# A change to a kernel

A Trainium2 kernel in raw Bass. Each change is traced through the code before it is run; then its result is given, and at the end why.

## The inputs

From the reference program:

~~~python
D_MODEL = 1024
BATCH = 1
SEQ = 512
DEPTH = 2
HEAD_DIM = 64
SWA_HEADS = 6
SWA_WIDTH = SWA_HEADS * HEAD_DIM
DILATED_BRANCHES = ((128, 1), (512, 4), (2048, 16))
SWA_BLOCK = 128
S5_CHANNELS = 256
S5_GROUP = 16
S5_GROUPS = S5_CHANNELS // S5_GROUP
S5_STATE = 64
S5_DT_MIN = 1e-3
S5_DT_MAX = 1e-1
MLA_HEADS = 6
MLA_NOPE = 64
MLA_ROPE = 32
MLA_QK = MLA_NOPE + MLA_ROPE
MLA_V = 64
MLA_WIDTH = MLA_HEADS * MLA_V
MLA_Q_LORA = 256
MLA_KV_LORA = 128
ROPE_THETA = 10000.0
ATTN_BLOCK = 128
D_MIX = SWA_WIDTH + S5_CHANNELS + MLA_WIDTH
IN_SPLITS = (SWA_WIDTH, SWA_WIDTH, SWA_WIDTH, S5_CHANNELS, MLA_Q_LORA, MLA_KV_LORA, MLA_ROPE)
IN_COLS = 3 * SWA_WIDTH + S5_CHANNELS + MLA_Q_LORA + MLA_KV_LORA + MLA_ROPE
T5_BUCKETS = 32
T5_MAX_DISTANCE = 2048
PEER_KEYS = 128
PEER_EXPERTS = PEER_KEYS * PEER_KEYS
PEER_HEADS = 8
PEER_TOPK = 16
PEER_DKEY = 256
PEER_BLOCK = 128
EPS = 1e-6
kernel_name = "hybrid_swa_s5_mla_peer_trunk"
~~~

The reference program's inputs, by name, type and shape:

~~~text
x: float32 [1, 512, 1024]
c: float32 [1, 1024]
w_in: float32 [2, 1024, 1824]
w_out: float32 [2, 1024, 1024]
mix_gain: float32 [2, 1024]
norm1_gain: float32 [2, 1024]
norm2_gain: float32 [2, 1024]
w_ada: float32 [2, 1024, 6144]
b_ada: float32 [2, 6144]
rel_bias: float32 [6, 32]
swa_q_gain: float32 [2, 64]
swa_k_gain: float32 [2, 64]
mla_q_lora_gain: float32 [2, 256]
mla_kv_lora_gain: float32 [2, 128]
w_uq: float32 [2, 256, 576]
w_ukv: float32 [2, 128, 768]
mla_q_gain: float32 [2, 96]
mla_k_gain: float32 [2, 96]
s5_a_re: float32 [2, 16, 64]
s5_a_im: float32 [2, 16, 64]
s5_b_re: float32 [2, 16, 64, 16]
s5_b_im: float32 [2, 16, 64, 16]
s5_c_re: float32 [2, 16, 16, 64]
s5_c_im: float32 [2, 16, 16, 64]
s5_d: float32 [2, 256]
s5_log_dt: float32 [2, 16]
w_glu: float32 [2, 256, 256]
b_glu: float32 [2, 256]
peer_wq: float32 [2, 1024, 2048]
peer_subkeys: float32 [2, 8, 2, 128, 128]
peer_u: float32 [2, 16384, 1024]
peer_v: float32 [2, 16384, 1024]
~~~

## The kernel

This version passes the check below. Parts that the changes do not touch are left out, as marked.

~~~python
import math
from contextlib import ExitStack
import numpy as np
import concourse.bass as bass
from concourse import mybir
ALU = mybir.AluOpType
ACT = mybir.ActivationFunctionType
AX = mybir.AxisListType
F32 = mybir.dt.float32
I32 = mybir.dt.int32
U32 = mybir.dt.uint32
P = 128
D = 1024
KD = D // P
S = 512
T = S // P
DEPTH = 2
TILES = DEPTH * T
# ... lines 19 to 21 left out
S5C = 256
GROUPS = 16
STATE = 64
GC = 16
SJ = GROUPS * STATE // P
NOPE = 64
ROPE = 32
HALFR = ROPE // 2
QK = NOPE + ROPE
QLORA = 256
KVLORA = 128
KEYS = 128
EXPERTS = KEYS * KEYS
# ... lines 35 to 40 stand in the diff
DIAGS = 4
HALF = P // 2
EPS = 1e-6
BUCKETS = 32
MAXDIST = 2048
BRANCHES = ((128, 1), (512, 4), (2048, 16))
NEG = -1e30
LOWEST = -3e38
HIGHEST = 3e38
GELU_S = math.sqrt(0.044715)
GELU_T = math.sqrt(2.0 / math.pi)
ROUND = 1.5 * 2.0 ** 23
ROUND13 = 1.5 * 2.0 ** 10
# ... lines 54 to 57 left out
WIDE = 256
CHUNK = KD * WIDE
ADA_W = CHUNK + WIDE
# ... lines 61 to 68 left out
def constants():
# ... lines 70 to 73 left out
    mult = sum(((dist >= 0) & (dist % dil == 0) & (dist <= window)).astype(np.float32)
               for window, dil in BRANCHES)
# ... lines 76 to 93 left out
    pack[:, CP_LIST:CP_LIST + TOPK] = np.arange(TOPK)
# ... lines 95 to 105 left out
        ins.then_inc(sem, 1)
        return n
    def __call__(self, ins, sem=None):
        n = self.mark(ins, sem)
        self.eng.wait_ge(sem or self.own, n)
class Feed:
    def __init__(self, work):
        self.work = work
        self.due = next(work, None)
    def upto(self, step):
        while self.due is not None and self.due <= step:
            self.due = next(self.work, None)
ADA_IN = {0: (0, 1, 2, 4, 3), 1: (5,), T - 1: (0, 1), T: (2, 4, 3), T + 1: (5,)}
# ... lines 119 to 134 stand in the diff
    order = []
    for j in range(TILES):
        ada = [("ada", l, 4 * r + c) for l, r in ada_rows(j) for c in range(4)]
        wi = [("wi", j, i) for i in range(8)]
        if j == 0:
            order += ada[:8] + wi[:1] + ada[8:12] + wi[1:5] + ada[12:13] + wi[5:7] + ada[13:14] + wi[7:] + ada[14:16]
            order += [("glu", j, 0), ("uk", j, 0)] + ada[16:]
        else:
            order += wi + ada + [("glu", j, 0), ("uk", j, 0)]
        order += [("wo", j, i) for i in range(4)] + [("wq", j, i) for i in range(8)]
    return order
def build(nc, a, out):
    outer = ExitStack()
    with outer:
# ... lines 149 to 151 left out
        def place(name, shape, dt=F32, offset=None):
            nonlocal top
            size = -(-4 * math.prod(shape[1:]) // 32) * 32
            if offset is None:
                offset = top
                top += size
            assert offset + size <= CEILING, (name, offset, size)
            return nc.alloc_sbuf_tensor_at(name, shape, dt, offset=offset)
# ... lines 160 to 181 left out
        ADP = place("ADP", [P, WIDE])
        IDX = place("IDX", [P, 2, SLOTS], U32)
        GATE = place("GATE", [P, 2, SLOTS])
        G1C = place("G1C", [P, DEPTH, KD])
        MODC = place("MODC", [P, 2, 2, KD])
        MAG = place("MAG", [P, DEPTH, SJ])
        CAR = place("CAR", [P, 2, SJ])
        V0 = place("V0", [P, 24])
        RS = place("RS", [P, 24])
        NT = place("NT", [P, 24])
        VN = place("VN", [P, 2])
        RN = place("RN", [P, 2])
        NMX = place("NMX", [P, 4])
# ... lines 195 to 201 stand in the diff
        base = top
        ZB = [place(f"ZB{i}", [P, 4, P], offset=base + 2048 * i) for i in range(7)]
        YT, SQ5, G5, YB = (place(s, [P, 2, P], offset=base + 1024 * i) for i, s in enumerate(("YT", "SQ5", "G5", "YB")))
        PB = place("PB", [P, 2, S], offset=base)
        PT = place("PT", [P, 2, S], offset=base + 4096)
        BM = place("BM", [P, 2, S], offset=base + 8192)
        QTS = place("QTS", [P, 3, P], offset=base + 12288)
        SQ = place("SQ", [P, D], offset=base + 14336)
        QTM = place("QTM", [QK, HEADS, P], offset=base + 14336)
        CT = place("CT", [P, 3, P], offset=base + 18432)
        QM = place("QM", [P, HEADS, QK], offset=base + 19968)
        KC = place("KC", [P, HEADS, QK], offset=base + 22272)
        UT = place("UT", [P, 2, P], offset=base + 24576)
        PRJ = place("PRJ", [P, 1184], offset=base + 25600)
        R7 = place("R7", [P, 7, ROPE], offset=base + 30336)
        HM = place("HM", [P, D], offset=base + 31232)
        KR = place("KR", [P, 1, ROPE], offset=base + 35328)
        BRI = place("BRI", [P, 2, SJ, 32], offset=base + 18432)
        BBS = place("BBS", [P, 2, SJ, 32], offset=base + 20480)
        BT = place("BT", [P, SJ, 32], offset=base + 22528)
        S5P = place("S5P", [P, 3, SJ], offset=base + 36608)
        STP = place("STP", [P, P], offset=base + 35456)
        K5 = place("K5", [P, 20, SJ], offset=base + 35968)
        SC = place("SC", [P, 2 * PH, KEYS], offset=base)
        T1 = place("T1", [P, 2 * PH, TOPK], offset=base + 8192)
        I1 = place("I1", [P, 2 * PH, TOPK], U32, offset=base + 9216)
# ... lines 228 to 238 stand in the diff
        sel = nc.alloc_sbuf_tensor_at("sel", [BUCKETS + 2, HEADS + 1], F32, offset=FLOOR + 2560)
        flip = nc.alloc_sbuf_tensor_at("flip", [P, P], F32, offset=FLOOR + 2592)
        wr = nc.alloc_sbuf_tensor_at("wr", [HEADS + 1, TOEP], F32, offset=FLOOR + 3136)
        ccol = nc.alloc_sbuf_tensor_at("ccol", [P, 3, KD], F32, offset=FLOOR + 5696)
        BMr = nc.alloc_sbuf_tensor_at("BMr", [P, HEADS + 1, S], F32, offset=FLOOR + 8192)
        WF = nc.alloc_sbuf_tensor_at("WF", [P, FIRST, ADA_W], F32, offset=FLOOR + 24576)
        PS = outer.enter_context(nc.psum_tensor("PS", [P, 8, 512], F32))
        toep = nc.dram_tensor("toep", (HEADS + 1, TOEP), F32, kind="Internal").ap()
        bmd = nc.dram_tensor("bmd", (HEADS + 1, P, S), F32, kind="Internal").ap()
        xmid = nc.dram_tensor("xmid", (TILES, P, D), F32, kind="Internal").ap()
        xend = nc.dram_tensor("xend", (T, P, D), F32, kind="Internal").ap()
        dve_step, act_step, route_step = sem("dve_step"), sem("act_step"), sem("route_step")
        consts, bias_in, lp_in, s5b_in, gb_in = (sem(s) for s in ("consts", "bias_in", "lp_in", "s5b_in", "gb_in"))
# ... lines 252 to 258 left out
        w_done = sem("w_done")
# ... lines 260 to 263 left out
        u_ev, bu_mm, rotated, prod, y_mm, s5_y, s5_sq, s5_z, s5_th, s5_g, s5_gate, s5_yb = (
            sem(f"s5_{s}") for s in ("u_ev", "bu_mm", "rotated", "prod", "y_mm", "y", "sq", "z", "th", "g", "gate", "yb"))
# ... lines 266 to 272 left out
        q_mm, q_ev, s_ev, s_mm = sem("q_mm"), sem("q_ev"), sem("s_ev"), sem("s_mm")
        g_in, g_exp, idx_done = sem("g_in"), sem("g_exp"), sem("idx_done")
# ... lines 275 to 277 left out
        number = {c: n for n, c in enumerate(order)}
        ada_number = {c: m for m, c in enumerate(x for x in order if x[0] == "ada")}
        first = number[("wi", 1, 0)]
        slot, turn, before, held = [], [], [], {}
        for n in range(len(order)):
            b = n % (2 + FIRST) if n < first else n % 2
            before.append(held.get(b))
            held[b] = n
            slot.append(b)
            turn.append(16 * slot.count(b))
# ... lines 288 to 291 left out
        def sp_program(sp):
            stores = {"xm": 0, "xf": 0}
            def chunk(c):
                kind, j, i = c
                n = number[c]
                if before[n] is not None:
                    sp.wait_ge(w_done, before[n] + 1)
# ... lines 299 to 310 left out
                if kind == "wq":
                    m = PH * j + i
                    if m >= 2:
                        sp.wait_ge(s_mm, m - 1)
                    sp.dma_start(SKT[:, m % 2, :], a["p_sk"][l, :, i * WIDE:(i + 1) * WIDE]).then_inc(sk_in[m % 2], 16)
# ... lines 316 to 352 left out
            for j in range(TILES):
                l, t = divmod(j, T)
                mine = order[number[("wi", j, 0)]:number[("wo", j, 2)]]
                if j == 0:
                    mine = order[6:number[("wo", 0, 2)]]
                for c in mine:
# ... lines 359 to 383 left out
                chunk(("wq", j, 0))
                chunk(("wq", j, 1))
                sp.wait_ge(n2_h, j + 1)
                sp.dma_start(xmid[j], XM[:, :]).then_inc(xm_out, 16)
                for i in range(2, 8):
                    chunk(("wq", j, i))
                if j >= 1:
                    load_f(j - 1)
                if j + 1 < TILES:
                    sp.wait_ge(xm_out, 16 * (j + 1))
                    if j + 1 < T:
                        src = a["x"][0, (j + 1) * P:(j + 2) * P, :]
                    else:
                        sp.wait_ge(xf_out, 16 * (j + 2 - T))
                        src = xend[j + 1 - T]
                    sp.dma_start(XM[:, :], src).then_inc(xm_in, 16)
            store_f(TILES - 2)
            load_f(TILES - 1)
            store_f(TILES - 1)
            sp.wait_ge(xf_out, 16 * TILES)
        def pool_program(pool):
# ... lines 405 to 412 stand in the diff
                if n >= RING:
                    pool.wait_ge(summed, n - RING + 1)
                pool.indirect_dma_start(
                    out=ring[n % RING], out_offset=None, in_=table,
                    in_offset=bass.IndirectOffsetOnAxis(ap=IDX[:, k % 2, s:s + 1], axis=0)).then_inc(ring_in[n % RING], 16)
        def pe_program(pe):
            def ada(chunks, step, bank=4):
                def combine(c):
                    m, r = ada_number[c], c[2] // 4
                    pe.wait_ge(ad_ev, m + 1)
                    if m >= 1:
                        pe.wait_ge(ad_out, m)
                    if r < 2:
# ... lines 426 to 428 left out
                    else:
                        last = pe.matmul(PS[:, bank + 1, 0:WIDE], SEL, ADP[:, :], start=True, stop=True)
                    last.then_inc(ad_mm, 1)
                for i, c in enumerate(chunks):
                    yield step + i // 2
                    n, m = number[c], ada_number[c]
# ... lines 435 to 437 left out
                    for k in range(KD + 1):
                        g = 32 * (k % 4)
                        last = pe.matmul(PS[g:g + 32, bank, 0:WIDE], CBC[:, k, :], weights(n)[:, k * WIDE:(k + 1) * WIDE],
                                         start=(k < 4), stop=(k >= 5), skip_group_check=True)
                    last.then_inc(w_done, 1)
# ... lines 443 to 450 left out
            def tile(j):
                l, t = divmod(j, T)
                kcols = slice(t * P, (t + 1) * P)
                yield at(j, 2)
                pe.wait_ge(n1_h, j + 1)
                pe.wait_ge(q_ev, PH * j) if j else pe.wait_ge(ad_out, 8)
# ... lines 457 to 461 left out
                n = number[("wi", j, 0)]
                pe.wait_ge(w_in[slot[n]], turn[n])
                pe.wait_ge(n1_ev, KD * (j + 1))
                for h in range(2):
                    for k in range(KD):
                        last = pe.matmul(PS[:, 4, h * P:(h + 1) * P],
                                         weights(n)[:, k * WIDE + h * P:k * WIDE + (h + 1) * P], HT[:, k, :],
                                         start=(k == 0), stop=(k == KD - 1))
                last.then_inc(w_done, 1)
# ... lines 471 to 477 left out
                if j >= 1:
                    pe.wait_ge(s_ev, PH * j)
                for h in range(2):
                    for c in range(2):
                        for q in range(4):
                            r = slice(32 * q, 32 * q + 32)
# ... lines 484 to 491 left out
                for i in range(1, 8):
                    yield at(j, 6 + i)
                    n, w = number[("wi", j, i)], PIECES[i][1]
# ... lines 495 to 502 left out
                    last.then_inc(w_done, 1)
# ... lines 504 to 519 left out
                if more:
                    pe.wait_ge(wi_ev, 7 * (j + 1))
                    yield from ada(more, at(j, 13))
# ... lines 523 to 538 left out
                n = number[("glu", j, 0)]
# ... lines 540 to 545 left out
                last.then_inc(w_done, 1)
                yield at(j, 16)
                n = number[("uk", j, 0)]
# ... lines 549 to 560 left out
                last.then_inc(w_done, 1)
# ... lines 562 to 573 left out
                for i, src in enumerate((QM, KC)):
# ... lines 575 to 578 left out
                def logits(i):
# ... lines 580 to 582 left out
                    if i < HEADS:
                        r = slice(i % 2 * HD, i % 2 * HD + HD)
# ... lines 585 to 629 left out
                for i in range(4):
                    yield at(j, 36 + i)
                    n = number[("wo", j, i)]
# ... lines 633 to 639 left out
                    for k in range(KD):
                        last = pe.matmul(PS[:, 6 + i % 2, 0:WIDE], HT[:, k, :], weights(n)[:, k * WIDE:(k + 1) * WIDE],
                                         start=(k == 0), stop=(k == KD - 1))
                    last.then_inc(w_done, 1)
# ... lines 644 to 650 left out
                def score(i):
                    m = PH * j + i
                    pe.wait_ge(q_ev, m + 1)
                    pe.wait_ge(sk_in[m % 2], 16 * (m // 2 + 1))
                    pe.wait_ge(s_ev, m - 1) if i >= 2 else pe.wait_ge(wo_res, 4 * (j + 1))
                    for h in range(2):
                        last = pe.matmul(PS[:, 6 + i % 2, h * P:(h + 1) * P], QP[:, i % 2, h * P:(h + 1) * P],
                                         SKT[:, m % 2, h * P:(h + 1) * P], start=True, stop=True)
                    last.then_inc(s_mm, 1)
                for i in range(PH):
                    yield at(j, 42 + 1.5 * i)
                    m, n = PH * j + i, number[("wq", j, i)]
                    pe.wait_ge(w_in[slot[n]], turn[n])
                    pe.wait_ge(q_ev, m - 1) if i >= 2 else pe.wait_ge(n2_ev, 2 * (j + 1))
                    for h in range(2):
                        for k in range(KD):
                            last = pe.matmul(PS[:, 4 + i % 2, h * P:(h + 1) * P],
                                             weights(n)[:, k * WIDE + h * P:k * WIDE + (h + 1) * P], HT[:, k, :],
                                             start=(k == 0), stop=(k == KD - 1))
                    last.then_inc(w_done, 1)
                    if i >= 1:
                        score(i - 1)
                yield at(j, 42 + 1.5 * PH)
                score(PH - 1)
# ... lines 675 to 682 left out
            def background():
# ... lines 684 to 690 left out
                yield from ada([("ada", 0, i) for i in range(8)], at(0, 0))
                for j in range(TILES):
                    yield from tile(j)
            def pair(k, i):
                m = PAIRS * k + i
# ... lines 696 to 700 left out
                for c in range(2):
                    for q in range(2):
                        row = ring[(n + q) % RING]
                        for r in range(2):
                            half = (r + q) % 2 * HALF
                            mm = pe.matmul(PS[half:half + HALF, 2 * c + r, :],
                                           DIAG[r * HALF:(r + 1) * HALF, (n + q) % DIAGS, :],
                                           row[r * HALF:(r + 1) * HALF, D + c * 512:D + (c + 1) * 512],
                                           start=(i == 0), stop=(i == PAIRS - 1), skip_group_check=True)
                        if c == 1:
                            mm.then_inc(summed, 1)
            def fold_sides(k):
                pe.wait_ge(sides_a, k + 1)
                pe.wait_ge(sides_d, k + 1)
                pe.wait_ge(s_ev, PH * min(k + 2, TILES))
# ... lines 716 to 722 left out
            for k in range(TILES):
                feed.upto(PHASE[k] - 1)
                for i in range(PAIRS):
# ... lines 726 to 729 left out
            fold_sides(TILES - 1)
        def act_program(act):
            link = Link(act, act_step)
            def ada_ev(chunks, step, bank=4):
                for i, c in enumerate(chunks):
                    yield step + i // 2
                    m, l, r, at_ = ada_number[c], c[1], c[2] // 4, c[2] % 4
                    act.wait_ge(w_done, number[c] + 1)
                    if m >= 1:
                        act.wait_ge(ad_mm, m)
                    act.activation(ADP[:, :], PS[:, bank, 0:WIDE], ACT.Copy).then_inc(ad_ev, 1)
# ... lines 741 to 743 left out
                    if r < 2:
                        act.activation(MODC[:, l, r, 2 * at_:2 * at_ + 2], PS[:, bank + 1, 0:4:2], ACT.Copy).then_inc(ad_out, 1)
                    else:
                        act.activation(MOD[:, (2, 4, 3, 5).index(r), at_ * WIDE:(at_ + 1) * WIDE], PS[:, bank + 1, 0:WIDE],
                                       ACT.Copy).then_inc(ad_out, 1)
            def setup(l):
                dt, tmp, w, sn, s2 = (K5[:, i, :] for i in range(5))
                act.wait_ge(s5b_in, 64 * (l + 1))
                act.activation(dt, S5P[:, 2, :], ACT.Exp).then_inc(k_act, 1)
                yield "rates"
                act.wait_ge(k_dve, 3 * l + 1)
                act.activation(MAG[:, l, :], tmp, ACT.Exp).then_inc(k_act, 1)
                act.wait_ge(k_dve, 3 * l + 2)
                act.activation(sn, w, ACT.Sin, scale=TWO_PI).then_inc(k_act, 1)
                act.activation(s2, w, ACT.Sin, scale=TWO_PI / 2).then_inc(k_act, 1)
                yield "turns"
                act.wait_ge(tab_f, l + 1)
                link(act.activation(CS[:, :, :], SN[:, :, :], ACT.Sin, scale=TWO_PI / 2))
                act.activation(SN[:, :, :], SN[:, :, :], ACT.Sin, scale=TWO_PI).then_inc(tab, 1)
# ... lines 763 to 770 stand in the diff
                    act.wait_ge(bw_tp, 2 * l + h + 1)
                    act.activation(BW[:, :, h, :], PS[:, 6 + h, 0:2 * P], ACT.Copy).then_inc(bw_ev, 1)
            def head(j, step):
                l = j // T
                if step == 0:
                    act.wait_ge(xm_in, 16 * (j + 1))
                    if j:
                        act.wait_ge(mx_tp, 2 * j)
                    act.activation(HM[:, :], XM[:, :], ACT.Square, accum_out=VN[:, 0:1]).then_inc(n1_ss, 1)
                elif step == 1:
                    act.wait_ge(n1_rs, j + 1)
                    act.activation(HM[:, :], XM[:, :], ACT.Copy, scale=RN[:, 0:1]).then_inc(n1_h, 1)
                elif step == 2:
                    if j:
                        act.wait_ge(w_done, number[("wq", j - 1, 7)] + 1)
                    act.wait_ge(modc, l + 1)
                    for k in range(KD):
                        if k % 4 == 0:
                            act.wait_ge(n1_tp, 2 * j + k // 4 + 1)
                        act.activation(HT[:, k, :], PS[:, 4 + k // 4, k % 4 * P:(k % 4 + 1) * P], ACT.Identity,
                                       scale=MODC[:, l, 1, k:k + 1], bias=MODC[:, l, 0, k:k + 1]).then_inc(n1_ev, 1)
                elif step == 3:
                    act.wait_ge(w_done, number[("wi", j, 0)] + 1)
                    if j >= 2:
                        act.wait_ge(folded, j - 1)
                    act.activation(UT[:, :, :].rearrange("p h n -> p (h n)"), PS[:, 4, 0:WIDE], ACT.Copy).then_inc(u_ev, 1)
            def tile(j):
# ... lines 798 to 813 stand in the diff
                    bw_evac(0)
                    side = ada_ev([("ada", 0, 4 * r + c) for r in (2, 4, 3) for c in range(4)], 0, 0)
                    next(side)
                    for _ in range(4):
                        next(side)
                for i in range(1, 8):
                    yield at(j, 6 + i)
                    w = PIECES[i][1]
                    act.wait_ge(w_done, number[("wi", j, i)] + 1)
                    if i == 1:
                        dst = PRJ[:, 768:1024]
                    elif i == 2:
                        dst = PRJ[:, 1024:1184]
                    elif i < 6:
                        dst = PRJ[:, (i - 3) * WIDE:(i - 2) * WIDE]
                    else:
                        dst = VS[:, t, (i - 6) * 192:(i - 5) * 192]
                    act.activation(dst, PS[:, 4 + i % 2, 0:w], ACT.Copy).then_inc(wi_ev, 1)
# ... lines 832 to 849 left out
                if more:
                    yield from ada_ev(more, at(j, 13))
# ... lines 852 to 855 left out
                for c, lo, hi in ((12, 768, 1024), (13, 1024, 1152)):
                    act.activation(PRJ[:, lo:hi], PRJ[:, lo:hi], ACT.Copy, scale=RS[:, c:c + 1]).then_inc(cn, 1)
                yield at(j, 14)
                act.wait_ge(cq_tp, j + 1)
                for i in range(3):
                    act.activation(CT[:, i, :], PS[:, 4, i * P:(i + 1) * P], ACT.Copy,
# ... lines 862 to 864 left out
                act.activation(QTS[:, :, :].rearrange("p h n -> p (h n)"), PS[:, 5, 0:384], ACT.Copy,
                               scale=LQ[:, 0:1]).then_inc(swa_ev, 1)
                act.wait_ge(swa_tp, 2 * j + 2)
                act.activation(KTS[:, :, kcols], PS[:, 6, 0:384].rearrange("p (h n) -> p h n", n=P), ACT.Copy,
                               scale=LP[:, LP_SK:LP_SK + 1]).then_inc(swa_ev, 1)
                act.wait_ge(w_done, number[("glu", j, 0)] + 1)
# ... lines 871 to 875 left out
                act.wait_ge(w_done, number[("uk", j, 0)] + 1)
                act.activation(VM[:, t, :], PS[:, 7, 0:384], ACT.Copy).then_inc(v_ev, 1)
# ... lines 878 to 881 left out
                act.activation(HM[:, SWA:SWA + S5C], PS[:, 7, 0:WIDE], ACT.Copy, scale=0.25).then_inc(yb_ev, 1)
# ... lines 883 to 887 left out
                act.activation(QTM[:, :, :].rearrange("p (b h) n -> p b (h n)", b=2), PS[0:QK, 4:6, 0:384], ACT.Copy,
                               scale=LQ[0:QK, 1:2]).then_inc(mla_ev, 1)
                act.wait_ge(mla_tp, 2 * j + 2)
                for b in range(2):
                    ev = act.activation(KTM[:, 3 * b:3 * b + 3, kcols],
                                        PS[0:QK, 6 + b, 0:384].rearrange("p (h n) -> p h n", n=P), ACT.Copy,
# ... lines 894 to 896 left out
                def evac(i):
# ... lines 898 to 901 left out
                    act.activation(PT[:, i % 2, 0:width], PS[:, 6, 0:width], ACT.Copy).then_inc(pev, 1)
# ... lines 903 to 919 left out
                for c, lo, hi in ((0, 0, SWA), (1, SWA, SWA + S5C), (2, SWA + S5C, D)):
                    act.activation(HM[:, lo:hi], HM[:, lo:hi], ACT.Copy, scale=RS[:, c:c + 1]).then_inc(mx_n, 1)
# ... lines 922 to 927 left out
                for k in range(KD):
                    if k % 4 == 0:
                        act.wait_ge(mx_tp, 2 * j + k // 4 + 1)
                    act.activation(HT[:, k, :], PS[:, 4 + k // 4, k % 4 * P:(k % 4 + 1) * P], ACT.Copy,
                                   scale=LP[:, LP_MIX + k:LP_MIX + k + 1]).then_inc(mx_ev, 1)
                yield at(j, 39)
                act.wait_ge(wo_res, 4 * (j + 1))
                act.activation(SQ[:, :], XM[:, :], ACT.Square, accum_out=VN[:, 1:2]).then_inc(n2_ss, 1)
                yield at(j, 41)
                for b in range(2):
                    act.wait_ge(n2_tp, 2 * j + b + 1)
                    act.activation(HT[:, 4 * b:4 * b + 4, :].rearrange("p k n -> p (k n)"), PS[:, 4 + b, :],
                                   ACT.Copy).then_inc(n2_ev, 1)
                def score_ev(i):
# ... lines 942 to 959 stand in the diff
                act.activation(ccol[:, 1, :], ccol[:, 0, :], ACT.Exp, scale=-1.0).then_inc(exp_c, 1)
                tables = setup(0)
                next(tables)
                head(0, 0)
                next(tables)
                next(tables, None)
                head(0, 1)
# ... lines 967 to 974 stand in the diff
                act.wait_ge(dotted, 2 * m + 2)
                act.activation(SQY[:, b, :], Y[:, b, :], ACT.Square, scale=GELU_S / GELU_T).then_inc(squared, 1)
                act.wait_ge(squared, m + 1)
                for q in range(2):
                    th = link.mark(act.activation(TH[:, b, q:q + 1], SQY[:, b, q:q + 1], ACT.Tanh,
                                                  scale=Y[:, b, q:q + 1], bias=Y[:, b, q:q + 1]))
                act.wait_ge(gated, m + 1)
                act.wait_ge(act_step, th)
                for q in range(2):
                    w = link.mark(act.activation(W[:, b, q:q + 1], TH[:, b, q:q + 1], ACT.Identity,
                                                 scale=G[:, b, q:q + 1], bias=G[:, b, q:q + 1]))
                act.wait_ge(act_step, w)
                for q in range(2):
# ... lines 988 to 990 left out
                    act.activation(DIAG[:, n % DIAGS, :], fold[:, :], ACT.Copy, scale=W[:, b, q:q + 1])\
                        .then_inc(diag_in, 1)
            def sides(k):
                act.wait_ge(summed, SLOTS * (k + 1))
                act.activation(SIDES[:, 0, :, :], PS[:, 0:2, :], ACT.Copy).then_inc(sides_a, 1)
            feed = Feed(background())
            feed.upto(-1)
            for k in range(TILES):
                feed.upto(PHASE[k] - 1)
                for i in range(PAIRS):
                    pair(k, i)
                    if k > 0 and i == 0:
                        sides(k - 1)
                    feed.upto(PHASE[k] + i)
# ... lines 1005 to 1011 stand in the diff
                link(dve.tensor_scalar(y.bitcast(I32), t.bitcast(I32), -1.0, float(0x5F3759DF), ALU.mult, ALU.add))
                for i in range(3):
                    link(dve.tensor_tensor(t, y, y, ALU.mult))
                    link(dve.scalar_tensor_tensor(t, t, -0.5, v, ALU.mult, ALU.mult))
                    last = dve.scalar_tensor_tensor(y, t, 1.5, y, ALU.add, ALU.mult)
                    if i < 2:
                        link(last)
                return last
            def once():
                dve.wait_ge(consts, 48)
                dve.wait_ge(exp_c, 1)
                link(dve.tensor_scalar(ccol[:, 1, :], ccol[:, 1, :], 1.0, None, ALU.add))
                link(dve.reciprocal(ccol[:, 2, :], ccol[:, 1, :]))
                link(dve.tensor_tensor(ccol[:, 0, :], ccol[:, 0, :], ccol[:, 2, :], ALU.mult))
                link(dve.tensor_copy(CBC[:, 0:KD, :], ccol[:, 0, :].unsqueeze(2).to_broadcast([P, KD, 32])))
                dve.tensor_copy(CBC[:, KD, :], CPK[:, CP_E0:CP_E0 + 1].to_broadcast([P, 32])).then_inc(cbc_in, 1)
# ... lines 1028 to 1040 left out
            def ada(chunks, step, bank=4):
                for i, c in enumerate(chunks):
                    m, l, r, at_ = ada_number[c], c[1], c[2] // 4, c[2] % 4
                    if r == 4:
                        yield step + i // 2
                        row = MOD[:, 1, at_ * WIDE:(at_ + 1) * WIDE]
                        dve.wait_ge(gb_in, 16 * (l + 1))
                        dve.wait_ge(ad_mm, m + 1)
                        link(dve.scalar_tensor_tensor(row, PS[:, bank + 1, 0:WIDE], 1.0, row, ALU.add, ALU.mult), ad_out)
                    else:
                        link.count["ad_out"] = m + 1
                    if (r, at_) == (1, 3):
                        yield step + i // 2
# ... lines 1054 to 1062 left out
            def setup(l):
# ... lines 1064 to 1077 left out
                stp = STP[:, :].unsqueeze(1).to_broadcast([P, SJ, P])
                link(dve.tensor_tensor(SN[:, :, :], stp, whi.unsqueeze(2).to_broadcast([P, SJ, P]), ALU.mult))
                link(dve.tensor_scalar(CS[:, :, :], SN[:, :, :], ROUND, ROUND, ALU.add, ALU.subtract))
                link(dve.tensor_tensor(SN[:, :, :], SN[:, :, :], CS[:, :, :], ALU.subtract))
                yield "phase"
                link(dve.tensor_tensor(CS[:, :, :], stp, wlo.unsqueeze(2).to_broadcast([P, SJ, P]), ALU.mult))
# ... lines 1084 to 1107 left out
                crb = cr.unsqueeze(2).to_broadcast([P, SJ, 32])
                cib = ci.unsqueeze(2).to_broadcast([P, SJ, 32])
# ... lines 1110 to 1121 left out
            def tile(j):
# ... lines 1123 to 1147 left out
                for h in range(2):
# ... lines 1149 to 1151 left out
                    for o, z, part in ((zr, z0, 0), (zi, z1, 1)):
                        for q in range(4):
                            jj = 4 * h + q
                            first = CAR[:, part, jj:jj + 1] if t else 0.0
                            done = link.mark(dve.tensor_tensor_scan(
                                o[:, q, :], MAG[:, l, jj:jj + 1].to_broadcast([P, P]), z[:, q, :], first, ALU.mult, ALU.add))
# ... lines 1158 to 1187 left out
                if more:
                    yield from ada(more, at(j, 13))
# ... lines 1190 to 1199 left out
                dve.tensor_tensor(x, x, RS[:, 0:12].unsqueeze(2).to_broadcast([P, 12, HD]), ALU.mult).then_inc(swa_n, 1)
# ... lines 1201 to 1216 left out
                link.mark(dve.tensor_tensor(QM[:, :, 0:NOPE], PS[:, 4, 0:384].rearrange("p (h c) -> p h c", c=NOPE),
                                            RS[:, 0:6].unsqueeze(2).to_broadcast([P, HEADS, NOPE]), ALU.mult))
                link.mark(dve.tensor_tensor(R7[:, 0:6, :], PS[:, 5, 0:192].rearrange("p (h c) -> p h c", c=ROPE),
                                            RS[:, 6:12].unsqueeze(2).to_broadcast([P, HEADS, ROPE]), ALU.mult))
                link(dve.tensor_tensor(KC[:, :, 0:NOPE], PS[:, 6, 0:384].rearrange("p (h c) -> p h c", c=NOPE),
                                       RS[:, 12:18].unsqueeze(2).to_broadcast([P, HEADS, NOPE]), ALU.mult))
# ... lines 1223 to 1226 left out
                cb, sb_ = (CPK[:, o + t * HALFR:o + (t + 1) * HALFR].unsqueeze(1).to_broadcast([P, 7, HALFR])
# ... lines 1228 to 1237 left out
                dve.tensor_copy(KC[:, :, NOPE:QK], KR[:, :, :].to_broadcast([P, HEADS, ROPE])).then_inc(mla_n, 1)
                width = (t + 1) * P
                def finish(g):
# ... lines 1241 to 1245 left out
                    dve.tensor_tensor(HM[:, y0:y0 + SWA].rearrange("p (h c) -> p h c", c=HD),
                                      PS[:, 7, 0:384].rearrange("p (h c) -> p h c", c=HD),
                                      RDN[:, 6 * g:6 * g + 6].unsqueeze(2).to_broadcast([P, HEADS, HD]),
# ... lines 1249 to 1272 left out
                for i in range(4):
                    yield at(j, 36 + i)
                    cols = slice(i * WIDE, (i + 1) * WIDE)
                    dve.wait_ge(w_done, number[("wo", j, i)] + 1)
# ... lines 1277 to 1279 left out
                    res = HM[:, cols]
                    link(dve.tensor_tensor(res, PS[:, 6 + i % 2, 0:WIDE], MOD[:, 0, cols], ALU.mult))
                    dve.tensor_tensor(XM[:, cols], XM[:, cols], res, ALU.add).then_inc(wo_res, 1)
                yield at(j, 40)
                h2 = H2[:, j % 2, :]
                dve.wait_ge(n2_ss, j + 1)
                link(dve.tensor_scalar(VN[:, 1:2], VN[:, 1:2], 1.0 / D, EPS, ALU.mult, ALU.add))
                link(rsqrt(VN[:, 1:2], RN[:, 1:2], 1))
                dve.wait_ge(ad_out, ada_done(l, 3))
                dve.wait_ge(wo_res, 4 * (j + 1))
                link(dve.scalar_tensor_tensor(h2, XM[:, :], RN[:, 1:2], MOD[:, 1, :], ALU.mult, ALU.mult))
                dve.tensor_tensor(h2, h2, MOD[:, 2, :], ALU.add).then_inc(n2_h, 1)
                yield from route(j)
# ... lines 1293 to 1299 stand in the diff
                    ins.then_inc(route_step, 1)
                early = j + 1 < TILES
                def next_norm():
                    nonlocal early
                    if early and now >= at(j + 1, 1):
                        early = False
                        norm1(j + 1)
                def top16(values, tops, places):
                    for half in range(2):
                        part = slice(8 * half, 8 * half + 8)
                        step(dve.max(tops[:, part], values))
                        dve.wait_ge(route_step, routed)
                        step(dve.max_index(places[:, part], tops[:, part], values))
                        if half == 0:
# ... lines 1314 to 1366 stand in the diff
                    for side in range(2):
                        top16(SC[:, 2 * h + side, :], T1[:, 2 * h + side, :], I1[:, 2 * h + side, :])
                        now += 0.65
                        yield now
                        next_norm()
                    dve.wait_ge(route_step, routed)
                    step(dve.tensor_tensor(CA[:, :, :], T1[:, 2 * h, :].unsqueeze(2).to_broadcast([P, TOPK, TOPK]),
# ... lines 1374 to 1384 stand in the diff
                    next_norm()
            def background():
                yield at(0, 0)
                once()
                yield from ada([("ada", 0, i) for i in range(8)], at(0, 0))
                for j in range(TILES):
                    yield from tile(j)
# ... lines 1392 to 1397 stand in the diff
                    row = ring[n % RING][:, 0:D]
                    dve.scalar_tensor_tensor(row, row, GELU_T, H2[:, k % 2, :], ALU.mult, ALU.mult,
                                             accum_out=Y[:, b, q:q + 1]).then_inc(dotted, 1)
                dve.wait_ge(dotted, 2 * m + 2)
                dve.tensor_tensor(G[:, b, :], Y[:, b, :], GATE[:, k % 2, 2 * i:2 * i + 2], ALU.mult).then_inc(gated, 1)
            def sides(k):
                dve.wait_ge(summed, SLOTS * (k + 1))
                dve.tensor_copy(SIDES[:, 1, :, :], PS[:, 2:4, :]).then_inc(sides_d, 1)
            def finish(k):
                dve.wait_ge(folded, k + 1)
                dve.wait_ge(xf_in, 16 * (k + 1))
                dve.wait_ge(ad_out, ada_done(k // T, 5))
                sums = PS[:, 6:8, :]
# ... lines 1411 to 1415 left out
            for k in range(TILES):
                feed.upto(PHASE[k] - 1)
                for i in range(PAIRS):
# ... lines 1419 to 1424 left out
            sides(TILES - 1)
            finish(TILES - 1)
# ... lines 1427 to 1442 left out
def kernel(**inputs):
    import numpy as _np
    import concourse.bacc as _bacc
    from concourse import mybir as _mybir
    from concourse.bass_utils import run_bass_kernel_spmd as _run
# ... lines 1448 to 1454 left out
    laid["p_wo"] = _np.concatenate([rows(v["w_out"][:, :, i * WIDE:(i + 1) * WIDE], WIDE) for i in range(4)], axis=2)
    laid["p_wq"] = _np.concatenate([rows(v["peer_wq"][:, :, i * WIDE:(i + 1) * WIDE], WIDE) for i in range(8)], axis=2)
    laid["p_sk"] = v["peer_subkeys"].transpose(0, 4, 1, 2, 3).reshape(DEPTH, P, PH * 2 * KEYS)
# ... lines 1458 to 1462 left out
    ada = [_np.concatenate([rows(v["w_ada"][:, :, i * WIDE:(i + 1) * WIDE], WIDE),
                            _np.broadcast_to(v["b_ada"][:, None, i * WIDE:(i + 1) * WIDE], (DEPTH, P, WIDE))], axis=2)
# ... lines 1465 to 1494 left out
    laid["p_uv"] = _np.concatenate([v["peer_u"], v["peer_v"]], axis=-1).reshape(DEPTH * EXPERTS, 2 * D)
# ... lines 1496 to 1505 left out
~~~

## The check

Each version is built for the chip and then run in the instruction-level simulator with its race detector on. The run must end, and the outputs must be finite and agree with the reference within bounds. A version can fail by a data race, a semaphore race, a deadlock, NaN or inf, wrong values, a read of memory that it has not written, or a refusal by the build. The simulator fills memory that was never written with NaN and refuses most reads of bytes that still belong to an earlier tile.

## Change 1, to the kernel above

~~~diff
--- before.py
+++ after.py
@@ -35,6 +35,9 @@
 PH = 8
 TOPK = 16
 SLOTS = PH * TOPK
+BATCH = 2
+BATCHES = PH // BATCH
+LOT = SLOTS // BATCHES
 PAIRS = SLOTS // 2
 RING = 8
 FIRST = 4
@@ -119,16 +122,27 @@
 def shift(j):
     return 2 * len(ADA_IN.get(j, ())) if j > 0 else 0
 def clocks():
-    start, phase = [-PAIRS], [0]
+    start, phase = [-LEAD], [0]
     for j in range(1, TILES + 1):
-        start.append(max(phase[j - 1], start[j - 1] + shift(j - 1) + TAIL - 3))
+        start.append(max(phase[j - 1], start[j - 1] + shift(j - 1) + TAIL - 5))
         phase.append(max(phase[j - 1] + PAIRS, start[j] + shift(j) + READY) if j < TILES else None)
     return start, phase
-READY = 56
+LEAD = 58
+READY = 54
 TAIL = 65
 START, PHASE = clocks()
 def at(j, step):
     return START[j] + step + (shift(j) if step >= 14 else 0)
+def route_clock(j):
+    heads, batches, now = [], [], at(j, 43)
+    for h in range(PH):
+        now = max(now, at(j, 43.5 + 1.5 * h))
+        heads.append(now)
+        now += 2.0
+        if h % BATCH == BATCH - 1:
+            batches.append(now)
+            now += 1.4
+    return heads, batches
 def ada_rows(j):
     return [(0 if j < T - 1 else 1, r) for r in ADA_IN.get(j, ())]
 def chunk_order():
@@ -195,7 +209,7 @@
         DEN = place("DEN", [P, 2 * HEADS])
         RDN = place("RDN", [P, 2 * HEADS])
         Y, SQY, TH, G, W = (place(f"v_{s}", [P, 4, 2]) for s in ("y", "sq", "th", "g", "w"))
-        SU = place("SU", [P, PH // 2])
+        SU = place("SU", [P, BATCH])
         eye = CPK[:, CP_EYE:CP_EYE + P]
         SEL = CPK[:, CP_SEL:CP_SEL + P]
         ring = [ringbuf[:, b, :] for b in range(RING)]
@@ -228,11 +242,11 @@
         I1f = place("I1f", [P, 2 * PH, TOPK], offset=base + 10240)
         B1 = place("B1", [P, PH, TOPK], offset=base + 11264)
         BC = place("BC", [P, PH, TOPK], U32, offset=base + 11776)
-        EQ = place("EQ", [P, SLOTS // 2, TOPK], offset=base + 12288)
+        EQ = place("EQ", [P, LOT, TOPK], offset=base + 12288)
         CA = place("CA", [P, TOPK, TOPK], offset=base + 16384)
-        B2 = place("B2", [P, 2, SLOTS // 2], U32, offset=base + 17408)
-        B2f = place("B2f", [P, 2, SLOTS // 2], offset=base + 17920)
-        EX = place("EX", [P, 2, SLOTS // 2], offset=base + 18432)
+        B2 = place("B2", [P, 2, LOT], U32, offset=base + 17408)
+        B2f = place("B2f", [P, 2, LOT], offset=base + 17920)
+        EX = place("EX", [P, 2, LOT], offset=base + 18432)
         QP = place("QP", [P, 2, WIDE], offset=base + 18944)
         SIDES = place("SIDES", [P, 2, 2, S], offset=base + 18944)
         rows = nc.alloc_sbuf_tensor_at("rows", [BUCKETS + 2, TOEP], F32, offset=FLOOR + 0)
@@ -405,8 +419,8 @@
             table = a["p_uv"]
             for n in range(TILES * SLOTS):
                 k, s = divmod(n, SLOTS)
-                if s % (SLOTS // 2) == 0:
-                    pool.wait_ge(idx_done, 2 * k + 1 + s // (SLOTS // 2))
+                if s % LOT == 0:
+                    pool.wait_ge(idx_done, BATCHES * k + 1 + s // LOT)
                 if n == 0:
                     pool.wait_ge(w_done, first)
                     pool.wait_ge(bmd_in, 16)
@@ -763,8 +777,8 @@
                 link(act.activation(CS[:, :, :], CS[:, :, :], ACT.Square, scale=math.sqrt(2.0)))
                 act.activation(CS[:, :, :], CS[:, :, :], ACT.Copy, scale=-1.0, bias=1.0).then_inc(tab, 1)
             def gates(j, g):
-                act.wait_ge(g_in, 2 * j + g + 1)
-                gate = GATE[:, j % 2, g * SLOTS // 2:(g + 1) * SLOTS // 2]
+                act.wait_ge(g_in, BATCHES * j + g + 1)
+                gate = GATE[:, j % 2, g * LOT:(g + 1) * LOT]
                 act.activation(gate, gate, ACT.Exp).then_inc(g_exp, 1)
             def bw_evac(l):
                 for h in range(2):
@@ -798,16 +812,17 @@
                 l, t = divmod(j, T)
                 kcols = slice(t * P, (t + 1) * P)
                 owed = j > 0
+                last = route_clock(j - 1)[1][-1] + 0.5 if j else None
                 for step in range(2 if j == 0 else 0, 4):
-                    if owed and at(j - 1, TAIL - 1) <= at(j, step):
+                    if owed and last <= at(j, step):
                         owed = False
-                        yield at(j - 1, TAIL - 1)
-                        gates(j - 1, 1)
+                        yield last
+                        gates(j - 1, BATCHES - 1)
                     yield at(j, step)
                     head(j, step)
                 if owed:
-                    yield at(j - 1, TAIL - 1)
-                    gates(j - 1, 1)
+                    yield last
+                    gates(j - 1, BATCHES - 1)
                 side = None
                 if j == 0:
                     yield at(j, 4)
@@ -942,18 +957,23 @@
                     act.wait_ge(s_mm, PH * j + i + 1)
                     act.activation(SC[:, 2 * i:2 * i + 2, :].rearrange("p h n -> p (h n)"), PS[:, 6 + i % 2, 0:WIDE],
                                    ACT.Copy).then_inc(s_ev, 1)
-                for i in range(PH):
+                due = [(b + 0.5, g) for g, b in enumerate(route_clock(j)[1][:-1])]
+                for i in range(PH + 1):
+                    while due and due[0][0] <= at(j, 42 + 1.5 * i):
+                        b, g = due.pop(0)
+                        yield b
+                        gates(j, g)
                     yield at(j, 42 + 1.5 * i)
-                    act.wait_ge(w_done, number[("wq", j, i)] + 1)
-                    if i >= 2:
-                        act.wait_ge(s_mm, PH * j + i - 1)
-                    act.activation(QP[:, i % 2, :], PS[:, 4 + i % 2, 0:WIDE], ACT.Copy).then_inc(q_ev, 1)
+                    if i < PH:
+                        act.wait_ge(w_done, number[("wq", j, i)] + 1)
+                        if i >= 2:
+                            act.wait_ge(s_mm, PH * j + i - 1)
+                        act.activation(QP[:, i % 2, :], PS[:, 4 + i % 2, 0:WIDE], ACT.Copy).then_inc(q_ev, 1)
                     if i >= 1:
                         score_ev(i - 1)
-                yield at(j, 42 + 1.5 * PH)
-                score_ev(PH - 1)
-                yield at(j, READY - 3)
-                gates(j, 0)
+                for b, g in due:
+                    yield b
+                    gates(j, g)
             def background():
                 yield at(0, 0)
                 act.wait_ge(consts, 48)
@@ -967,8 +987,8 @@
                 yield from ada_ev([("ada", 0, i) for i in range(8)], at(0, 0))
                 for j in range(TILES):
                     yield from tile(j)
-                yield at(TILES - 1, TAIL - 1)
-                gates(TILES - 1, 1)
+                yield route_clock(TILES - 1)[1][-1] + 0.5
+                gates(TILES - 1, BATCHES - 1)
             def pair(k, i):
                 m = PAIRS * k + i
                 b = m % 4
@@ -1005,7 +1025,7 @@
             sides(TILES - 1)
         def dve_program(dve):
             link = Link(dve, dve_step)
-            routed = 0
+            routed = batched = 0
             def rsqrt(v, y, n):
                 t = NT[:, 0:n]
                 link(dve.tensor_scalar(t.bitcast(I32), v.bitcast(I32), 1, None, ALU.logical_shift_right))
@@ -1293,7 +1313,8 @@
             def route(j):
                 nonlocal routed
                 l = j // T
-                now = at(j, 43)
+                heads, batches = route_clock(j)
+                now = heads[0]
                 def step(ins):
                     nonlocal routed
                     routed += 1
@@ -1314,53 +1335,50 @@
                             dve.wait_ge(route_step, routed)
                             step(dve.match_replace(values, tops[:, part], values, LOWEST))
                             dve.wait_ge(route_step, routed)
-                def group(g):
-                    nonlocal now
-                    heads = slice(4 * g, 4 * g + 4)
-                    gate = GATE[:, j % 2, g * SLOTS // 2:(g + 1) * SLOTS // 2].rearrange("p (h s) -> p h s", s=TOPK)
+                def batch(g):
+                    nonlocal now, batched
+                    mine = slice(BATCH * g, BATCH * (g + 1))
+                    gate = GATE[:, j % 2, g * LOT:(g + 1) * LOT].rearrange("p (h s) -> p h s", s=TOPK)
                     dve.wait_ge(route_step, routed)
-                    dve.tensor_tensor(gate, B1[:, heads, :], B1[:, heads, 0:1].to_broadcast([P, 4, TOPK]),
+                    dve.tensor_tensor(gate, B1[:, mine, :], B1[:, mine, 0:1].to_broadcast([P, BATCH, TOPK]),
                                       ALU.subtract).then_inc(g_in, 1)
-                    bc = BC[:, heads, :].rearrange("p h s -> p (h s)")
-                    step(dve.tensor_copy(I1f[:, 8 * g:8 * g + 8, :], I1[:, 8 * g:8 * g + 8, :]))
+                    bc = BC[:, mine, :].rearrange("p h s -> p (h s)")
+                    both = slice(2 * BATCH * g, 2 * BATCH * (g + 1))
+                    step(dve.tensor_copy(I1f[:, both, :], I1[:, both, :]))
                     step(dve.tensor_scalar(B2[:, 0, :], bc, 4, None, ALU.logical_shift_right))
                     step(dve.tensor_scalar(B2[:, 1, :], bc, 15, None, ALU.bitwise_and))
                     dve.wait_ge(route_step, routed)
                     step(dve.tensor_copy(B2f[:, :, :], B2[:, :, :]))
-                    yield now
-                    next_norm()
-                    i4 = I1f[:, 8 * g:8 * g + 8, :].rearrange("p (h j) k -> p h j k", j=2)
-                    eq4 = EQ[:, :, :].rearrange("p (h s) k -> p h s k", h=4)
+                    i4 = I1f[:, both, :].rearrange("p (h j) k -> p h j k", j=2)
+                    eq4 = EQ[:, :, :].rearrange("p (h s) k -> p h s k", h=BATCH)
                     lst = CPK[:, CP_LIST:CP_LIST + TOPK]
                     for i in range(2):
-                        now += 1.3
+                        now += 0.7
                         yield now
                         next_norm()
                         dve.wait_ge(route_step, routed)
-                        step(dve.tensor_tensor(EQ[:, :, :], B2f[:, i, :].unsqueeze(2).to_broadcast([P, SLOTS // 2, TOPK]),
-                                               lst.unsqueeze(1).to_broadcast([P, SLOTS // 2, TOPK]), ALU.is_equal))
+                        step(dve.tensor_tensor(EQ[:, :, :], B2f[:, i, :].unsqueeze(2).to_broadcast([P, LOT, TOPK]),
+                                               lst.unsqueeze(1).to_broadcast([P, LOT, TOPK]), ALU.is_equal))
                         dve.wait_ge(route_step, routed)
-                        step(dve.tensor_tensor(eq4, eq4, i4[:, :, i, :].unsqueeze(2).to_broadcast([P, 4, TOPK, TOPK]),
+                        step(dve.tensor_tensor(eq4, eq4, i4[:, :, i, :].unsqueeze(2).to_broadcast([P, BATCH, TOPK, TOPK]),
                                                ALU.mult))
                         dve.wait_ge(route_step, routed)
                         step(dve.tensor_reduce(EX[:, i, :], EQ[:, :, :], AX.X, ALU.add))
                     dve.wait_ge(route_step, routed)
                     step(dve.scalar_tensor_tensor(EX[:, 0, :], EX[:, 0, :], float(KEYS), EX[:, 1, :], ALU.mult, ALU.add))
                     dve.wait_ge(route_step, routed)
-                    dve.tensor_scalar(IDX[:, j % 2, g * SLOTS // 2:(g + 1) * SLOTS // 2], EX[:, 0, :],
-                                      float(l * EXPERTS), None, ALU.add).then_inc(idx_done, 1)
-                    now = max(now, at(j, READY - 2 if g == 0 else TAIL))
-                    yield now
-                    next_norm()
-                    dve.wait_ge(g_exp, 2 * j + g + 1)
+                    dve.tensor_scalar(IDX[:, j % 2, g * LOT:(g + 1) * LOT], EX[:, 0, :], float(l * EXPERTS), None,
+                                      ALU.add).then_inc(idx_done, 1)
+                    dve.wait_ge(g_exp, BATCHES * j + g + 1)
                     step(dve.tensor_reduce(SU[:, :], gate, AX.X, ALU.add))
                     dve.wait_ge(route_step, routed)
                     step(dve.reciprocal(SU[:, :], SU[:, :]))
                     dve.wait_ge(route_step, routed)
                     step(dve.scalar_tensor_tensor(gate, gate, 0.5 / GELU_T,
-                                                  SU[:, :].unsqueeze(2).to_broadcast([P, 4, TOPK]), ALU.mult, ALU.mult))
+                                                  SU[:, :].unsqueeze(2).to_broadcast([P, BATCH, TOPK]), ALU.mult, ALU.mult))
+                    batched += 1
                 for h in range(PH):
-                    now = max(now, at(j, 43.5 + 1.5 * h))
+                    now = heads[h]
                     yield now
                     next_norm()
                     dve.wait_ge(s_ev, PH * j + h + 1)
@@ -1374,11 +1392,11 @@
                                            T1[:, 2 * h + 1, :].unsqueeze(1).to_broadcast([P, TOPK, TOPK]), ALU.add))
                     dve.wait_ge(route_step, routed)
                     top16(CA[:, :, :].rearrange("p a b -> p (a b)"), B1[:, h, :], BC[:, h, :])
-                    now += 0.7
-                    if h == 3:
-                        yield from group(0)
-                    if h == PH - 1:
-                        yield from group(1)
+                    if h % BATCH == BATCH - 1:
+                        now = batches[h // BATCH]
+                        yield now
+                        next_norm()
+                        yield from batch(h // BATCH)
                 if early:
                     now = max(now, at(j + 1, 1))
                     yield now
@@ -1392,6 +1410,7 @@
             def pair(k, i):
                 m = PAIRS * k + i
                 b = m % 4
+                assert batched > (2 * m + 1) // LOT
                 for q in range(2):
                     n = 2 * m + q
                     dve.wait_ge(ring_in[n % RING], 16 * (n // RING + 1))
~~~

### Trace

1. Hunks in order.
- Constants: `BATCH=2`, `BATCHES=4`, `LOT=32`.
- Clocks: `LEAD=58`, `READY=54`, `TAIL-5`, new `route_clock`. This moves START on PE, ACT and DVE.
- `SU`: [P,4] to [P,2].
- `EQ`, `B2`, `B2f`, `EX`: 64 entries to 32, same offsets.
- Pool: waits on `idx_done` every 32 rows.
- ACT: `gates` on quarters, counts `g_in`; last gate moved in `tile`; merged score loop; final gate.
- DVE: `batched`, `route`, `batch(g)` (GATE, IDX, I1f, B2, EQ, EX, SU, `route_step`, `g_in`, `g_exp`, `idx_done`), call sites, and an assert in `pair`.

2. Clocks by hand. PAIRS=64; shifts are 2, 4, 6, 2 for tiles 1, 3, 4, 5. START = -58, 2, 64, 128, 192, 258, 320, 384, 448. PHASE = 0, 64, 128, 192, 256, 320, 384, 448. PHASE-START-shift is 58, 60, 64, 60, 58, 60, 64, 64. The 54 of `READY` never binds. START[j] stays at or above PHASE[j-1] throughout.

3. `route_clock`, relative to a tile's shifted start: heads 43.5, 45.5; batch 47.5; heads 48.9, 50.9; batch 52.9; heads 54.3, 56.3; batch 58.3; heads 59.7, 61.7; batch 63.7. Each batch takes its last yield 1.4 later, so the ends are 48.9, 54.3, 59.7 and 65.1.

4. Does `assert batched > (2 * m + 1) // LOT` hold when emitted? For tile k, pair i needs 4k + (2i+1)//32 + 1 batches. Pair 0 of k=0 comes after `feed.upto(-1)`, which is relative 57: batches 0 and 1 are done. Pair 16 needs two, pair 32 needs three (relative 90), pair 48 needs four (relative 106). The last batch ends at 65.1. For k=7, i=63: 1023//32=31, and batched is 32. The assert holds. `nonlocal now, batched` resolves `now` in `route` and `batched` in `dve_program`, since `route` does not assign the latter.

5. Pool. n=0 waits `idx_done` 1, s=32 waits 2, s=96 waits 4; tile 7 s=96 waits 28+1+3=32. `batch` increments once per call, 32 in total. Each wait covers the whole IDX slice `g*LOT:(g+1)*LOT` that its rows read. At n=0 Pool also waits `w_done` for all tile-0 chunks; PE reaches wq 7 at relative 52.5, before pair 0. This closes.

6. ACT/DVE gate handshake. ACT waits `g_in` 4j+g+1 at batch+0.5; DVE increments it at batch time. DVE waits `g_exp` 4j+g+1 only after the yield at batch+1.4. ACT emits gates 0..2 in order, then gate 3 in the next tile, so the counts are in order.

7. Merged ACT loop. Due times are 48.0, 53.4, 58.8. At i=4 (48.0) gate 0 comes before q_ev 4; DVE batch 0 needs only scores 0 and 1, evacuated at 43.5 and 45. At i=8 (54) gate 1 comes before `score_ev(7)`; batch 1 needs heads up to 3. Gate 2 follows at 58.8, after all scores. If rounding made 48.0 a shade late, the gate would slip to i=5 and still precede DVE's resume in dependency terms, because q_ev 4 and `score_ev(3)`, then ahead of it, wait only on PE. `if i < PH` keeps q_ev at 8 per tile, and `score_ev(i-1)` runs for 0..7. This closes.

8. Could interleaving with pairs form a cycle? DVE pair m needs ring row 2m+1, whose gather waits `summed` 2m-6, about PE and ACT pair m-4. ACT may therefore be held about three pairs behind DVE without a cycle. The worst skew comes from `next_norm`: ACT `head(j+1,1)` at relative 61, DVE at 59.7+1.3=61.0, or 61.7 if float rounding misses. That is one pair of skew. Gate 3: ACT 64.2, DVE 63.7. No cycle.

9. Last gate in ACT `tile`. For j=1, `last` is 6.2 and at(1,0..3) is 2..5, so the gate falls after head 3 through `if owed`, before step 7 (9). DVE ends route at 7.1, which is at(1,5.1); DVE work of tile 1 may bunch by a little over a step, inside the slack of step 8.

10. Are DVE same-engine reads ordered? The Trainium skill's Vector page warns that a following op can read a stale value unless a semaphore or an op stands between. `batch` opens with `dve.wait_ge(route_step, routed)` before B1, BC and I1. I1f and B2 are written, then waited, then B2f; each EQ write, multiply and reduce has a wait; EX is waited before the combine and before IDX. SU reduce, reciprocal and multiply each have a wait. The final GATE write is read by `pair`, behind `dve.wait_ge(dotted, 2 * m + 2)`, whose increments come from later ops on the strict FIFO. This closes.

11. Reuse of GATE and IDX halves: tile j writes parity j%2 at START[j]+47.5 or later, while pairs of j-2 ended by PHASE[j-1], at or below START[j]. DVE waited `ring_in` for all those gathers, so the IDX reads are over.

12. Shapes and addresses. `both` is 4 rows of I1f, rearranged to [P,2,2,16]; `eq4` is [P,2,16,16]; SU is [P,2] against a gate of [P,2,16]. EQ ends at base+14336, B2 at 17664, B2f at 18176, EX at 18688, below QP at 18944. No overlap among live buffers, and SU keeps its padded 32 bytes.

13. SIDES overlays QP. ACT `sides(j-1)` follows pair(j,0) at PHASE[j], at least 58 relative; `score_ev(7)` at 54 has already waited `s_mm` for the last QP read. UT overlays SIDES too: head 3 waits `folded`. This closes.

14. BM, at base+8192, overlays T1 to BC; its load for the next tile lies in left-out SP lines, as does any other reader of `idx_done` there. The same holds for the wait guarding MOD row 5. Tile 5 now starts at 258, so that rewrite is near 271 while `finish(3)` belongs to k=4 from 256; the margin shrinks by 4 but remains.

15. Weighing: no printed line fails. The riskiest new access is DVE's normalisation of a quarter of GATE after ACT's exponential, closed by `dve.wait_ge(g_exp, BATCHES * j + g + 1)`; the riskiest timing is a batch interleaved with pairs, closed by the assert and the ring slack. The remaining risk is in unseen waits. The forecast is a pass.

Verdict before the run: it passes the check (chance of passing: 83 in 100).

### Result

The version passed the check. It also gave the right result on a Trainium2 chip.

## Why change 1 passed

A near version failed with a data race:

~~~text
RaceCondition: Single-core race (core 0)
WRITE(SIDES_135) without proper synchronization with prior op READ(QP_134) which is PE instruction #4622, but this WRITE is only synchronized with PE instructions through #4620.
Prior Instruction I-10822 :  PE Matmult out=[dt.float32@PS_set+3712:[[4096, 128], [1, 128]]] in=[dt.float32@SKT_64_set+384:[[512, 128], [1, 128]], dt.float32@QP_134_set+384:[[512, 128], [1, 128]]] start_tensor_calc=True stop_tensor_calc=True tile_size=(128, 128) tile_position=(0, 0)  update:S[s_mm]++1
[cut]
~~~

From that version to this one:

~~~diff
--- before.py
+++ after.py
@@ -125,5 +125,5 @@
     start, phase = [-LEAD], [0]
     for j in range(1, TILES + 1):
-        start.append(max(phase[j - 1], start[j - 1] + shift(j - 1) + TAIL - 3))
+        start.append(max(phase[j - 1], start[j - 1] + shift(j - 1) + TAIL - 5))
         phase.append(max(phase[j - 1] + PAIRS, start[j] + shift(j) + READY) if j < TILES else None)
     return start, phase
~~~

The fragile place is the overlay of `SIDES` on `QP`, both at `offset=base + 18944`. `QP` is 2048 bytes and lies wholly inside ACT's half `SIDES[:, 0, :, :]`, which is 4096 bytes. Among the printed guards between the last score matmul and that write are `act.wait_ge(s_mm, PH * j + i + 1)` in `score_ev(7)`, if ACT issues `score_ev(7)` (relative 54) before `sides(k - 1)`, and the `summed` wait in `sides`, if PE issues `score(7)` before `pair(k - 1, 63)`. The pair loop runs `feed.upto(PHASE[k] - 1)`, `pair(k, 0)`, then `sides(k - 1)`, so PHASE minus shifted START must exceed 54.

With `TAIL - 5` the starts are -58, 2, 64, 128, 192, 258, 320, 384 and the smallest gap is 58, so the background has reached 57. With `TAIL - 3` tile 4 starts at 196 and tile 5 at 264. Then 196 + 6 + 54 = 256 and 264 + 2 + 54 = 320, gaps of exactly 54. The feed stops at 53, and `sides` is issued with only the `summed` wait.

The message shows this. Its read is `QP` +384 into `PS` +3712: bank 7, an odd head, `h` = 1, which fits `score(7)`. The writer's engine and the tile are not named; the bytes point to ACT, likely in tile 4. The deciding rule, that a write over an overlaid buffer needs proper synchronization covering another engine's last read, comes from the message; the gap arithmetic comes from the code.

The trace in hindsight. The forecast was right. Step 13 decided it, with the gaps from step 2: "at least 58 relative; `score_ev(7)` at 54". That is the bound the near version breaks.

Step 13 is also right in "UT overlays SIDES too": `SIDES` is 8192 bytes and ends at base+27136, and `UT` starts at base+24576, inside DVE's half. Step 8 is false as a general figure in "`head(j+1,1)` at relative 61": for tiles 2 and 6 the next start is 64 later, giving 65.

Step 8's ring-slack argument is partly a guess, since some lines of the pair code are left out; step 14 rests on left-out waits for `BM` and `MOD`. The passing run settles both for the simulator. The correct chip result is one run and does not prove the absence of races there.

To carry over. When a change shifts the start or phase clock of interleaved work, recompute the gap for every tile and check that a wait of the overwriting engine that covers the last read of each overlaid buffer, here `QP`, is still issued before the overwriting step, here `sides`.
